# A change to a kernel

A Trainium2 kernel in raw Bass. Each change is traced through the code before it is run; then its result is given, and at the end why.

## The inputs

From the reference program:

~~~python
D_MODEL = 1024
BATCH = 1
SEQ = 256
DEPTH = 2
DEC_BATCH = 8
DEC_SEQ = 8
PAST_LEN = 2048
PAGE_SIZE = 128
D_MIX = D_MODEL
D_SSD = D_MIX // 2
SSD_HEAD_DIM = 64
N_SSD_HEADS = D_SSD // SSD_HEAD_DIM
N_SSD_GROUPS = 2
SSD_HEADS_PER_GROUP = N_SSD_HEADS // N_SSD_GROUPS
D_STATE = 128
CONV_W = 4
CONV_DIM = D_SSD + 2 * N_SSD_GROUPS * D_STATE
D_ATTN = D_MIX - D_SSD
HEAD_DIM = 64
N_Q_HEADS = D_ATTN // HEAD_DIM
N_KV_HEADS = 2
Q_PER_KV = N_Q_HEADS // N_KV_HEADS
KV_DIM = N_KV_HEADS * HEAD_DIM
WINDOW = 128
BLOCK = 128
ROPE_THETA = 10000.0
N_META = 16
META_PAD = (-N_META) % BLOCK
IN_DIM = D_SSD + CONV_DIM + N_SSD_HEADS + D_ATTN + 2 * KV_DIM
D_FF = 2816
N_EXPERTS = 8
TOP_K = 2
MOE_BLOCK = 128
N_DENSE = (DEPTH + 1) // 2
N_MOE = DEPTH // 2
EPS = 1e-6
NEG = -1e30
ATTN_SCALE = HEAD_DIM ** -0.5
kernel_name = 'hymba_ssd_swa_sink_moe_step'
~~~

The reference program's inputs, by name, type and shape:

~~~text
x_prompt: float32 [1, 256, 1024]
x_sample: float32 [8, 8, 1024]
state_ssm: float32 [2, 8, 8, 64, 128]
state_conv: float32 [2, 8, 3, 1024]
cache_meta_k: float32 [2, 8, 16, 2, 64]
cache_meta_v: float32 [2, 8, 16, 2, 64]
cache_win_k: float32 [2, 8, 128, 2, 64]
cache_win_v: float32 [2, 8, 128, 2, 64]
meta_tokens: float32 [16, 1024]
norm_mix_w: float32 [2, 1024]
w_in: float32 [2, 1024, 2312]
conv_w: float32 [2, 4, 1024]
conv_b: float32 [2, 1024]
dt_bias: float32 [2, 8]
a_log: float32 [2, 8]
d_skip: float32 [2, 8]
ssd_norm_w: float32 [2, 512]
q_norm_w: float32 [2, 64]
k_norm_w: float32 [2, 64]
sinks: float32 [2, 8]
attn_norm_w: float32 [2, 512]
w_out: float32 [2, 1024, 1024]
norm_ffn_w: float32 [2, 1024]
w_gate: float32 [1, 1024, 2816]
w_up: float32 [1, 1024, 2816]
w_down: float32 [1, 2816, 1024]
w_router: float32 [1, 1024, 8]
moe_w_gate: float32 [1, 8, 1024, 2816]
moe_w_up: float32 [1, 8, 1024, 2816]
moe_w_down: float32 [1, 8, 2816, 1024]
~~~

## The kernel

This version passes the check below. Parts that the changes do not touch are left out, as marked.

~~~python
from contextlib import ExitStack
import numpy as np
import concourse.bass as bass
from concourse import mybir
F32 = mybir.dt.float32
U32 = mybir.dt.uint32
I32 = mybir.dt.int32
ALU = mybir.AluOpType
ACT = mybir.ActivationFunctionType
AX = mybir.AxisListType
D = 1024
DK = D // 128
# ... lines 13 to 16 left out
NT = NP + SB * ST
TILES = ((0, 128), (128, 128), (256, NT - 256))
# ... lines 19 to 56 left out
R_MIX, R_FFN, R_CW, R_CB, R_SSD, R_ATT = 0, 8, 16, 48, 56, 60
def constants():
# ... lines 59 to 65 left out
    parts = {"ident": np.eye(128, dtype=np.float32)}
    parts["upper"] = np.concatenate([rows(upper[a:a + n, UPPER[i][0]:]) for i, (a, n) in enumerate(TILES)], 1)
    parts["lower"] = np.concatenate([rows(lower[a:a + n, :LOWER[i]]) for i, (a, n) in enumerate(TILES)], 1)
    parts["halves"] = np.kron(np.eye(2), np.ones((64, 64))).astype(np.float32)
# ... lines 70 to 90 left out
    last = np.concatenate([(j <= i) & (i - j < WIN), np.ones((128, META), bool)], 1)
# ... lines 92 to 96 left out
    parts["batch"] = rows(np.concatenate([np.zeros((NP - 256, SB)), np.kron(np.eye(SB), np.ones((ST, 1)))]).astype(np.float32))
# ... lines 98 to 124 left out
def weight_loads(a, l):
# ... lines 126 to 144 left out
    if l == 0:
# ... lines 146 to 149 left out
        for i in range(DOWN_SLABS):
            loads = []
            for half in range(2):
                mine = [(j, f) for j, (h, f) in enumerate(blocks[4 * i:4 * i + 4]) if h == half]
# ... lines 154 to 160 left out
def hymba_step(nc, a, o):
# ... lines 162 to 164 left out
    for n, loads in enumerate(fixed):
# ... lines 166 to 171 left out
    with scope:
# ... lines 173 to 176 left out
        bank = [scope.enter_context(nc.psum_tensor(f"bank{i}", [128, 512], F32)) for i in range(8)]
# ... lines 178 to 184 left out
        arena = sb("arena", arena_cols)
# ... lines 186 to 189 left out
        xg_rows = nc.dram_tensor("xg_rows", [(PASSES * EXPERTS + 1) * SLOTS, D], F32, kind="Internal").ap()
        y_rows = nc.dram_tensor("y_rows", [(PASSES * EXPERTS + 1) * SLOTS, D], F32, kind="Internal").ap()
# ... lines 192 to 198 left out
        ident, halves, turn, cosT, sinT, iota = (C(x) for x in ("ident", "halves", "turn", "cos", "sin", "iota"))
# ... lines 200 to 205 left out
        def take(n):
            at[0] += n
            assert at[0] <= arena_cols, at[0]
            return arena[:, at[0] - n:at[0]]
# ... lines 210 to 229 left out
        tmp2 = [arena[:, at[0] - 2048 + 1008 * i:at[0] - 2048 + 1008 * (i + 1)].rearrange("p (j t) -> p j t", j=3)
# ... lines 231 to 262 left out
        h0_third = arena[:, at[0]:at[0] + 1024]
# ... lines 264 to 269 left out
        rstd = take(NT)
        rstd_m = take(NT)
        wdt = take(64).rearrange("p (k n) -> p k n", k=DK)
        xtok_in = arena[:, 9 * NT:9 * NT + 3 * D]
        xtok_in = xtok_in.rearrange("p (i n) -> p i n", i=3)
        squares = [arena[:, at9:at9 + DK * NT].rearrange("p (k t) -> p k t", k=DK) for at9 in (9 * NT + DK * RAWC + DK * NPAD, 9 * NT + DK * RAWC)]
        squares = [squares[0], squares[1], squares[0], squares[0]]
        hidT = arena[:, 0:FC * NT].rearrange("p (f t) -> p f t", f=FC)
        HALF = NT // 2
        up_s = arena[:, 7392:7392 + 2 * NT].rearrange("p (c t) -> p c t", c=2)
        gate_s = arena[:, 16888:16888 + 2 * NT].rearrange("p (c t) -> p c t", c=2)
        wsum = [[arena[:, a0 + 512 * i:a0 + 512 * i + 512].rearrange("p (k n) -> p k n", k=4) for i in range(3)] for a0 in (8896, 11464)]
        tsum = [arena[:, a0:a0 + 4 * HALF].rearrange("p (k t) -> p k t", k=4) for a0 in (13000, 15040, 15712)]
        p1, u2, u3, u4 = (arena[:, a0:a0 + HALF] for a0 in (13672, 16384, 16552, 16720))
        PRODUCTS = ((1, 2, 3), (4, 0, 5))
        rstd_f = rstd_m
        hn_tok = arena[:, 0:3072].rearrange("p (i n) -> p i n", i=3)
        x_tok = arena[:, 3072:6144].rearrange("p (i n) -> p i n", i=3)
        hid_ = arena[:, 6144:6144 + FC * SLOTS]
        xg_ = arena[:, 8944:8944 + DK * SLOTS]
        ytok = arena[0:SLOTS, 9840:9840 + D]
        yT = arena[:, 10864:10864 + DK * SLOTS]
        pick = arena[:, 10864:10864 + 3 * SLOTS].rearrange("p (i s) -> p i s", i=3)
        last_pick = arena[:, 11300:11300 + 3 * SLOTS].rearrange("p (i s) -> p i s", i=3)
        last_rows = arena[0:SLOTS, 8608:8608 + NT]
        xrows = arena[0:SLOTS, 13300:13300 + D]
        blank = arena[0:SLOTS, 10440:10440 + D]
        ysum = arena[:, 14400:14400 + 6 * D].rearrange("p (i c n) -> p i c n", i=3, c=2)
        gsil = [arena[:, 11760 + GROUP * SLOTS * i:11760 + GROUP * SLOTS * (i + 1)] for i in range(2)]
        route = arena[:, 12700:13100]
        w_row = arena[:, 14400:14400 + D]
        ranks = arena[:, 13120:13248]
        logitsT = arena[:, 13300:13300 + NT]
        rstd_t = arena[:, 13110:13113]
        def R(i, n=24, w=8):
            return route[:, i:i + n].rearrange("p (i e) -> p i e", e=w)
        sm = [0]
        def little(n):
            sm[0] += n
# ... lines 309 to 314 stand in the diff
        sink_s = [little(2) for _ in range(LAYERS)]
        dtb = [little(8) for _ in range(LAYERS)]
        alog = [little(8) for _ in range(LAYERS)]
        nega = little(8)
        dt = little(24).rearrange("p (i h) -> p i h", i=3)
        dta = little(24).rearrange("p (i h) -> p i h", i=3)
        dw = [little(24) for _ in range(5)]
        cstok = little(24).rearrange("p (i h) -> p i h", i=3)
        wdec = little(24).rearrange("p (i h) -> p i h", i=3)
        sink_c = [little(2) for _ in range(LAYERS)]
        nsink = [little(18) for _ in range(LAYERS)]
        nsink_s = [little(2) for _ in range(LAYERS)]
        nm, es, sums = little(18), little(18), little(18)
        nm_s, es_s, sums_s = little(2), little(2), little(2)
        rstd_y = little(2)
        csrow = rstd[0:8, :]
        ones = sb("ones", 128)
        slab_here = [sem(f"slab_here{i}") for i in range(RING)]
        slab_free = sem("slab_free")
        ident_here, const_here, tokens_here, params_here, small_here, sinks_here = (
            sem(x) for x in ("ident_here", "const_here", "tokens_here", "params_here", "small_here", "sinks_here"))
        conv_rows_here, caches_here, router_here = sem("conv_rows_here"), [sem(f"caches_here{i}") for i in range(2)], sem("router_here")
        h0_here = [sem(f"h0_here{i}") for i in range(4)]
        states_stored, kv_stored, outputs_stored = [sem(f"states_stored{i}") for i in range(2)], sem("kv_stored"), sem("outputs_stored")
        set_up, params_psum = sem("set_up"), sem("params_psum")
        xin_psum, xT_ready = sem("xin_psum"), sem("xT_ready")
        squares_ready, squares_added, sum_psum, rstd_ready, hn_ready = (sem(x) for x in ("squares_ready", "squares_added", "sum_psum", "rstd_ready", "hn_ready"))
        prev_psum, prev_ready = sem("prev_psum"), sem("prev_ready")
        proj_psum, proj_dve, proj_raw, proj_z = sem("proj_psum"), sem("proj_dve"), sem("proj_raw"), sem("proj_z")
        qksq_ready, qksum_psum, qkrstd_ready, qkn_ready, rot_psum, qk_ready = (
# ... lines 345 to 375 left out
        dve_step, act_step = sem("dve_step"), sem("act_step")
# ... lines 377 to 385 left out
        def _(sp):
            xp, xs, mt = a["x_prompt"][0], a["x_sample"].rearrange("b t d -> (b t) d"), a["meta_tokens"]
            sp.dma_start(xtok_in[0:META, 0, :], mt).then_inc(tokens_here, 16)
            sp.dma_start(xtok_in[META:128, 0, :], xp[0:112, :]).then_inc(tokens_here, 16)
            sp.dma_start(xtok_in[:, 1, :], xp[112:240, :]).then_inc(tokens_here, 16)
            sp.dma_start(xtok_in[0:16, 2, :], xp[240:256, :]).then_inc(tokens_here, 16)
            sp.dma_start(xtok_in[16:80, 2, :], xs).then_inc(tokens_here, 16)
            for n, loads in enumerate(fixed):
# ... lines 394 to 428 left out
                    e = sp.value_load(crowded[0:1, 1 + RANK_AT[k]:2 + RANK_AT[k]], min_val=0, max_val=EXPERTS - 1)
                else:
                    e = 0
                expert_slabs(k, e, RANK_AT[k + 1] if k < EXPERTS - 1 else None)
            fullest = sp.value_load(crowded[0:1, 0:1], min_val=0, max_val=8 * NT)
            yp, ys = o["y_prompt"][0], o["y_sample"].rearrange("b t d -> (b t) d")
            def outputs(done):
                sp.wait_ge(summed, done + 1)
                sp.dma_start(yp[0:112, :], x_tok[META:128, 0, :]).then_inc(tokens_stored, 16)
                sp.wait_ge(summed, done + 2)
                sp.dma_start(yp[112:240, :], x_tok[:, 1, :]).then_inc(tokens_stored, 16)
                sp.wait_ge(summed, done + 3)
                sp.dma_start(yp[240:256, :], x_tok[0:16, 2, :]).then_inc(tokens_stored, 16)
                sp.dma_start(ys, x_tok[16:80, 2, :]).then_inc(tokens_stored, 16)
            outputs(0)
            sp.wait_ge(tokens_stored, 16 * 4)
            with sp.If(fullest > 0):
                expert_rows(EXPERTS - 1, EXPERTS)
                with sp.Fori(1, PASSES) as b:
                    with sp.Fori(0, EXPERTS) as e:
                        expert_slabs(b * EXPERTS + e, e, b * EXPERTS + e + 1)
                outputs(3)
                sp.wait_ge(tokens_stored, 16 * 8)
        @block.gpsimd
        def _(pool):
            pool.memset(ones[:, :], 1.0).then_inc(set_up, 1)
            pool.memset(small[:, :], 0.0).then_inc(set_up, 1)
            pool.wait_ge(set_up, 2)
            pool.memset(eps, EPS).then_inc(set_up, 1)
            with nc.allow_non_contiguous_dma(reason="small tables"):
# ... lines 459 to 465 stand in the diff
                def sample_caches(l, half):
                    bs = slice(4 * half, 4 * half + 4)
                    pool.dma_start(winK[half], a["cache_win_k"][l, bs].rearrange("b w g d -> w b (g d)")).then_inc(caches_here[half], 16)
                    pool.dma_start(winV[half], a["cache_win_v"][l, bs].rearrange("b w g d -> w b (g d)")).then_inc(caches_here[half], 16)
                def meta_caches(l):
                    pool.dma_start(metK[:, :], a["cache_meta_k"][l].rearrange("b w g d -> (b w) (g d)")).then_inc(caches_here[0], 16)
                    pool.dma_start(metV[:, :, :], a["cache_meta_v"][l].rearrange("(h b) w g d -> (b w) h (g d)", h=2)).then_inc(caches_here[0], 16)
                def load_conv_rows(l):
                    pool.dma_start(conv_rows[0:24, :], a["state_conv"][l].rearrange("b r n -> (b r) n")).then_inc(conv_rows_here, 16)
                def load_tables(l):
                    for g in range(2):
                        half = slice(64 * g, 64 * g + 64)
                        pool.dma_start(qkw[2 * l][half, :], a["k_norm_w"][l].rearrange("(d o) -> d o", o=1)).then_inc(small_here, 16)
                        pool.dma_start(qkw[2 * l + 1][half, :], a["q_norm_w"][l].rearrange("(d o) -> d o", o=1)).then_inc(small_here, 16)
                        pool.dma_start(dskip[l][half, :], a["d_skip"][l][g:8:2].partition_broadcast(64)).then_inc(small_here, 16)
                    pool.dma_start(sinks[l], a["sinks"][l].partition_broadcast(128)).then_inc(small_here, 16)
                    pool.dma_start(dtb[l], a["dt_bias"][l].partition_broadcast(128)).then_inc(small_here, 16)
                    pool.dma_start(alog[l], a["a_log"][l].partition_broadcast(128)).then_inc(small_here, 16)
                load_conv_rows(0)
                pool.wait_ge(set_up, 3)
                pool.wait_ge(xin_psum, 4)
                load_tables(0)
                pool.wait_ge(proj_psum, 1)
                for l in range(LAYERS):
                    if l:
                        pool.wait_ge(hid_ready, 1)
                        load_conv_rows(l)
                        pool.wait_ge(small_here, 16 * 9 * l)
                        load_tables(l)
                        pool.memset(blank[:, :], 0.0).then_inc(set_up, 1)
                        pool.wait_ge(set_up, 4)
# ... lines 497 to 560 left out
                for i, (t0, n) in enumerate(TILES):
# ... lines 562 to 571 left out
                def rows_back(rows, paced=False):
                    for i, (t0, n) in enumerate(TILES):
# ... lines 574 to 584 left out
                with pool.If(fullest > 0):
                    with pool.Fori(1, PASSES) as b:
                        with pool.Fori(0, EXPERTS) as e:
                            expert_rows(b * EXPERTS + e, b * EXPERTS + e, b * EXPERTS + e - 1)
                    pool.wait_ge(placed, 5)
                    rows_back(more_of)
                    for i in range(3):
                        pool.wait_ge(y_here[i], 64)
            pool.wait_ge(outputs_stored, 16 * LAYERS * (2 + 2 * (3 + SB)))
            pool.wait_ge(kv_stored, 32 * LAYERS)
            for i in range(2):
                pool.wait_ge(states_stored[i], 64 * LAYERS)
        @block.tensor
        def _(pe):
            mm = nc.tensor.matmul
            owed = [0]
            def pay(ins):
                if owed[0]:
                    ins.then_inc(slab_free, 1)
                    owed[0] -= 1
                return ins
            def half_rows(i, half):
                t0, n = TILES[i]
                where = bank[((2, 5, 4), (6, 1, 2))[half][i]]
                for k in range(4 * half, 4 * half + 4):
                    ins = nc.tensor.transpose(where[0:n, 128 * (k % 4):128 * (k % 4) + 128], xT[:, k, t0:t0 + n], ident)
                ins.then_inc(xtok_psum, 1)
            def norm_sums(n):
                first = FOLDED[n]
# ... lines 614 to 620 stand in the diff
                i.then_inc(sum_psum, 1)
            pe.wait_ge(ident_here, 16)
            pe.wait_ge(set_up, 3)
            pe.wait_ge(tokens_here, 80)
            for k in range(DK):
                if k >= 4:
                    pe.wait_ge(xT_ready, k - 3)
                for i, (t0, n) in enumerate(TILES):
                    ins = nc.tensor.transpose(bank[1 + k % 4][:, t0:t0 + n], xtok_in[0:n, i, 128 * k:128 * k + 128], ident[0:n, 0:n])
                ins.then_inc(xin_psum, 1)
            pe.wait_ge(params_here, 16 * 7 * LAYERS)
# ... lines 632 to 643 stand in the diff
                        ins = mm(out, w[:, k, c0:c0 + 128], hnT[:, k, :], start=(k == 0), stop=(k == DK - 1))
                        if k < DK - 1:
                            pay(ins)
                    return ins
                def sl(n):
                    return slab(s0 + n).rearrange("p (k n) -> p k n", k=DK)
                wait_slab(pe, s0)
                vdt = slab(s0)[:, 0:DK * 136].rearrange("p (k n) -> p k n", k=DK)
                for i, (t0, n) in enumerate(TILES):
                    for k in range(DK):
                        if i == 0:
                            pe.wait_ge(hn_ready, 8 * 2 * l + k + 1)
                        ins = mm(bank[1][0:n, 136 * i:136 * i + 136], hnT[:, k, t0:t0 + n], vdt[:, k, :], start=(k == 0), stop=(k == DK - 1))
                ins.then_inc(proj_psum, 1)
                owed[0] += 1
                wait_slab(pe, s0 + 1)
                column_chunk(bank[2][:, 0:NT], slab(s0 + 1)[:, 0:DK * 128].rearrange("p (k n) -> p k n", k=DK), 0).then_inc(proj_psum, 1)
                owed[0] += 1
                for c in range(4):
                    if c >= 2:
                        pe.wait_ge(proj_dve, 7 * l + (2 if c == 2 else 3))
                    for k in range(DK):
                        if c == 0 and k % 4 == 0:
                            wait_slab(pe, s0 + 2 + k // 4)
                        w = slab(s0 + 2 + k // 4).rearrange("p (k n) -> p k n", k=4)[:, k % 4, :]
                        for g in range(2):
                            ins = mm(bank[1 + (2 + c) % 4][64 * g:64 * g + 64, 0:NT], w[:, 256 * g + 64 * c:256 * g + 64 * c + 64], hnT[:, k, :], start=(k == 0), stop=(k == DK - 1))
                        if k < DK - 1:
                            pay(ins)
                    ins.then_inc(proj_psum, 1)
# ... lines 674 to 702 left out
                def running_sums():
                    pe.wait_ge(dt_dve, 3 * (l + 1))
                    for i, (t0, n) in enumerate(TILES):
                        mm(bank[6][0:8, UPPER[i][0]:NT], dta[0:n, i, :], upper[0:n, UOFF[i]:UOFF[i] + NT - t0], start=(i == 0), stop=(i == 2), skip_group_check=True)
                    for j, (j0, nj) in enumerate(TILES):
                        for i in range(j + 1):
                            n = TILES[i][1]
                            c0 = UOFF[i] + j0 - UPPER[i][0]
                            mm(bank[5][0:nj, 8 * j:8 * j + 8], upper[0:n, c0:c0 + nj], dta[0:n, i, :], start=(i == 0), stop=(i == j))
                    for j, (j0, nj) in enumerate(TILES):
                        for i in range(j, 3):
                            n = TILES[i][1]
# ... lines 715 to 717 left out
                def key_rows():
                    pe.wait_ge(qk_ready, 5 * l + 1)
                    for i, (t0, n) in enumerate(TILES):
                        ins = nc.tensor.transpose(bank[7][0:n, 128 * i:128 * i + 128], qk[:, 0, t0:t0 + n], ident)
# ... lines 722 to 737 left out
                def turn_probs(hd):
                    P, T = probs_of[hd % 2], bank[5 + hd % 2]
                    pe.wait_ge(exp_ready, 8 * l + hd + 1)
                    nc.tensor.transpose(T[:, 0:128], P[:, 0:128], ident)
                    nc.tensor.transpose(T[:, 128:256], P[:, 128:256], ident)
                    nc.tensor.transpose(T[:, 256:384], P[:, 256:384], ident).then_inc(probT_psum, 1)
# ... lines 744 to 763 left out
                def turn_last_probs():
                    pe.wait_ge(c_exp_ready, l + 1)
                    wait_probT(7)
                    for g in range(2):
                        ins = nc.tensor.transpose(bank[6][:, 128 * g:128 * g + 128], cprob[:, g, 0:128], ident)
                    ins.then_inc(c_probT_psum, 1)
                    pe.wait_ge(s_KT_ready, 2 * l + 1)
                    for g in range(2):
                        nc.tensor.transpose(bank[5][0:16, 256 * g:256 * g + 128], cprob[:, g, 128:144], ident)
                        ins = nc.tensor.transpose(bank[5][0:16, 256 * g + 128:256 * g + 256], cprob[:, g, 144:160], ident)
# ... lines 774 to 784 left out
                def meta_keys():
                    pe.wait_ge(caches_here[0], 64 * (l + 1))
                    pe.wait_ge(qkrstd_ready, 5 * (l + 1))
                    nc.tensor.transpose(bank[3][:, 0:128], metK[:, :], ident).then_inc(keys_psum, 1)
                def window_keys(half):
# ... lines 790 to 794 left out
                    for b in range(4):
                        ins = nc.tensor.transpose(bank[5 + half][:, 128 * b:128 * b + 128], winK[half][:, b, :], ident)
# ... lines 797 to 815 left out
                def turn_sample_probs(half):
# ... lines 817 to 827 left out
                    for g in range(2):
                        nc.tensor.transpose(T[:, 128 * g:128 * g + 128], sprob[:, g, win:win + 128], ident)
                        nc.tensor.transpose(U[0:80, 128 * g:128 * g + 128], sprob[:, g, new:new + 80], ident)
                        ins = nc.tensor.transpose(U[0:64, 256 + 128 * g:384 + 128 * g], sprob[:, g, met:met + 64], ident)
                    ins.then_inc(s_probT_psum, 1)
                def turn_tails(half):
# ... lines 834 to 838 left out
                    for k in range(4 * half, 4 * half + 4):
                        ins = nc.tensor.transpose(bank[7][0:27, 128 * (k % 4):128 * (k % 4) + 128], tail_cols[:, k, :], ident)
# ... lines 841 to 896 left out
                def token_rows(out, chunks, i):
                    t0, n = TILES[i]
                    for c, k in enumerate(chunks):
                        ins = nc.tensor.transpose(out[0:n, 128 * c:128 * c + 128], xbc[:, k, t0:t0 + n], ident)
                    return ins
                def pairs_of_tokens(g):
                    for j, (j0, nj) in enumerate(TILES):
# ... lines 904 to 906 left out
                def states_turned(pr):
# ... lines 908 to 911 left out
                    for b in range(SB):
                        ins = nc.tensor.transpose(bank[(2, 7)[b // 4]][:, 128 * (b % 4):128 * (b % 4) + 128], h0[pr][:, b, :], ident)
# ... lines 914 to 928 left out
                def outputs_of_pair(pr):
# ... lines 930 to 933 left out
                    for hh in range(2):
                        h = 2 * pr + hh
                        pe.wait_ge(M_ready, 8 * l + h + 1)
                        for j, (j0, nj) in enumerate(TILES):
# ... lines 938 to 957 left out
                def group_sums(g):
                    pe.wait_ge(mixsq_ready, 3 * l + 2 + g)
                    for c in range(2):
                        ins = mm(bank[1][:, 0:NT], ones[:, :], group_squares[:, c, :], start=(c == 0), stop=(c == 1))
# ... lines 962 to 993 left out
                for i in range(2):
                    pe.wait_ge(tok_ready, 5 * l + 3 + i)
                    for c in range(4):
                        ins = nc.tensor.transpose(bank[(1, 7)[i]][:, 128 * c:128 * c + 128], ytile[i][:, 128 * c:128 * c + 128], ident)
                    ins.then_inc(yturn_psum, 1)
                nc.tensor.transpose(bank[0][:, 256:384], yrest, ident).then_inc(yturn_psum, 1)
# ... lines 1000 to 1003 left out
                for c in range(4):
                    ins = mm(bank[6][:, 0:80], ones[:, :], att_squares[:, c, :], start=(c == 0), stop=(c == 3))
# ... lines 1006 to 1069 left out
                if l:
# ... lines 1071 to 1076 left out
                    for i, (t0, n) in enumerate(TILES):
                        ins = mm(bank[7][0:n, 8 * i:8 * i + 8], logitsT[:, t0:t0 + n], C("expert"), start=True, stop=True)
                    ins.then_inc(logit_psum, 1)
                pe.wait_ge(xT_ready, 8 + 16 * l + 7)
                norm_sums(2 * l + 1)
# ... lines 1082 to 1132 left out
            for j in range(3):
                nj = TILES[j][1]
                for i in range(j, 3):
                    n = TILES[i][1]
                    after = lower[0:n, LOFF[1] + 128:LOFF[1] + 128 + nj] if i == j else ones[0:n, 0:nj]
                    ins = mm(bank[7][0:nj, 32 + 8 * j:40 + 8 * j], after, m[0:n, i, :], start=(i == j), stop=(i == 2))
            ins.then_inc(count_psum, 1)
            pe.wait_ge(rstd_ready, 4)
            for i, (t0, n) in enumerate(TILES):
                ins = mm(bank[0][0:n, 400 + i:401 + i], rstd_f[0:1, t0:t0 + n], ones[0:1, 0:1], start=True, stop=True)
            ins.then_inc(count_psum, 1)
            half_rows(0, 1)
            for i in range(3):
                n = TILES[i][1]
                ins = mm(bank[3][:, 0:8], ones[0:n, :], m[0:n, i, :], start=(i == 0), stop=(i == 2))
# ... lines 1148 to 1152 left out
            for c in range(DK):
# ... lines 1154 to 1157 left out
                for i, (t0, n) in enumerate(TILES):
# ... lines 1159 to 1164 left out
            def turn_rows(k, rows):
                pe.wait_ge(xrows_here, 16 * k + 16)
                for c in range(DK):
                    ins = nc.tensor.transpose(bank[c // 4][:, rows * (c % 4):rows * (c % 4) + rows], xrows[0:rows, 128 * c:128 * c + 128], ident[0:rows, 0:rows])
# ... lines 1169 to 1172 left out
            def expert_pass(k, rows, rows_next, first=False):
# ... lines 1174 to 1200 left out
                if first:
                    pe.wait_ge(last_picked, 1)
                    for i, (t0, n) in enumerate(TILES):
                        ins = nc.tensor.transpose(bank[0][0:ROWS_AT[-1], t0:t0 + n], last_pick[0:n, i, 0:ROWS_AT[-1]], ident[0:n, 0:n])
# ... lines 1205 to 1229 left out
                for c in range(DK):
                    ins = nc.tensor.transpose(bank[(2, 7)[c // 4]][0:rows, 128 * (c % 4):128 * (c % 4) + 128], yT[:, rows * c:rows * c + rows], ident)
# ... lines 1232 to 1239 left out
            for i, (t0, n) in enumerate(TILES):
                for half in range(2):
                    mm(bank[(3, 4, 5, 6, 2, 7)[2 * i + half]][0:n, :], last_rows[0:ROWS_AT[-1], t0:t0 + n], ytok[0:ROWS_AT[-1], 512 * half:512 * half + 512], start=True, stop=True).then_inc(last_psum, 1)
# ... lines 1243 to 1252 left out
        def _(act):
            step = [0]
            def link(ins):
                step[0] += 1
                ins.then_inc(act_step, 1)
                act.wait_ge(act_step, step[0])
            f = nc.scalar.activation
            def exp_and_ln():
                nc.scalar.preload_act_table_set("natural_log_exp_and_others")
            def silu_table():
                nc.scalar.preload_act_table(ACT.Silu)
            with nc.allow_non_contiguous_dma(reason="small tables"):
                act.dma_start(ident, a["const"][:, 0:128]).then_inc(ident_here, 16)
                prow = conv_[:, 128:256]
                for l in range(LAYERS):
                    r = PARAM_ROWS * l
                    def row(r0, n, src):
                        act.dma_start(prow[r + r0:r + r0 + n, :], src).then_inc(params_here, 16)
                    row(R_MIX, 8, a["norm_mix_w"][l].rearrange("(k p) -> k p", p=128))
                    row(R_FFN, 8, a["norm_ffn_w"][l].rearrange("(k p) -> k p", p=128))
                    row(R_CW, 32, a["conv_w"][l].rearrange("w (k p) -> (w k) p", p=128))
                    row(R_CB, 8, a["conv_b"][l].rearrange("(k p) -> k p", p=128))
                    row(R_SSD, 4, a["ssd_norm_w"][l].rearrange("(k p) -> k p", p=128))
                    for g in range(2):
                        act.dma_start(prow[r + R_ATT:r + R_ATT + 4, 64 * g:64 * g + 64],
                                       a["attn_norm_w"][l][256 * g:256 * g + 256].rearrange("(c d) -> c d", d=64)).then_inc(params_here, 16)
            def half_rows(i, half):
                act.wait_ge(xtok_psum, 3 * half + i + 1)
                n = TILES[i][1]
                f(x_tok[0:n, i, 512 * half:512 * half + 512], bank[((2, 5, 4), (6, 1, 2))[half][i]][0:n, :], ACT.Copy).then_inc(xtok_act, 1)
            def norm(n, out):
                for k in range(DK):
                    act.wait_ge(xT_ready, 8 * n + k + 1)
                    f(squares[n][:, k, :], xT[:, k, :], ACT.Square).then_inc(squares_ready, 1)
                if n == 3:
                    half_rows(0, 0)
# ... lines 1289 to 1299 stand in the diff
                        act.wait_ge(decay_exp, 8 * l + 2 * pr)
                    act.dma_start(decay_rows, head_sums_kept[l, 2 * pr:2 * pr + 2].rearrange("h t -> (h t)").partition_broadcast(128)).then_inc(decay_rows_here, 16)
                def squared(n):
                    act.wait_ge(proj_dve, 7 * l + 3 + n)
                    if n >= 2:
                        act.wait_ge(qk_ready, 5 * l + n - 1)
                    f(tmp2[n % 2][:, 0, :], qk[:, n, :], ACT.Square).then_inc(qksq_ready, 1)
                def head_rstd(n):
                    t = tmp2[n % 2][:, 1, :]
                    act.wait_ge(qksum_psum, 5 * l + n + 1)
                    link(f(t, bank[3][:, 0:NT], ACT.Ln, scale=1.0 / 64, bias=eps))
                    f(t, t, ACT.Exp, scale=-0.5).then_inc(qkrstd_ready, 1)
                def raw_chunk(j):
                    act.wait_ge(proj_psum, 18 * l + 7 + j)
                    if j == 0:
                        act.wait_ge(prev_ready, l + 1)
                    src = bank[1 + j % 2]
                    f(raw[:, j, 3:NP + 3], src[:, 0:NP], ACT.Copy)
                    f(raw[:, j, S0:NPAD].rearrange("p (b t) -> p b t", t=ST + 3)[:, :, 3:ST + 3],
                      src[:, NP:NT].rearrange("p (b t) -> p b t", t=ST), ACT.Copy).then_inc(proj_raw, 1)
                    act.wait_ge(proj_raw, 16 * l + 2 * j + 1)
                    p = PARAM_ROWS * l + j
                    f(conv[:, j, 0:NCONV], raw[:, j, 0:NCONV], ACT.Identity, scale=params[:, p + R_CW:p + R_CW + 1],
                      bias=params[:, p + R_CB:p + R_CB + 1]).then_inc(proj_raw, 1)
                def z_chunk(c):
                    act.wait_ge(proj_psum, 18 * l + 15 + c)
                    f(zs[:, c, :], bank[1 + c % 2][:, 0:NT], ACT.Copy if c < 2 else ACT.Silu).then_inc(proj_z, 1)
                def xbc_chunks(k):
                    f(xbc[:, k:k + 2, 0:NP], conv[:, k:k + 2, 0:NP], ACT.Silu)
                    for c in (k, k + 1):
                        ins = f(xbc[:, c, NP:NT].rearrange("p (b t) -> p b t", t=ST), samples_of_conv(conv, c), ACT.Silu)
                    ins.then_inc(xbc_ready, 2)
                def exps(hd):
                    P, n = probs_of[hd % 2], 2 * hd
                    act.wait_ge(negmax_ready, 8 * l + hd + 1)
                    f(P[:, 0:128], P[:, 0:128], ACT.Exp, scale=-1.0, bias=nm[:, n:n + 1], accum_out=sums[:, n:n + 1])
                    f(P[:, 128:384], P[:, 128:384], ACT.Exp, scale=-1.0, bias=nm[:, n + 1:n + 2], accum_out=sums[:, n + 1:n + 2]).then_inc(exp_ready, 1)
                def probsT(hd):
# ... lines 1338 to 1340 left out
                    f(probsT_of[hd % 2][:, :], bank[5 + hd % 2][:, 0:384], ACT.Copy).then_inc(probT_odd, 1)
                def last_exps():
                    act.wait_ge(c_negmax_ready, 2 * l + 1)
                    for g in range(2):
                        ins = f(cprob[:, g, :], cprob[:, g, :], ACT.Exp, scale=-1.0, bias=nm[:, 16 + g:17 + g], accum_out=sums[:, 16 + g:17 + g])
                    ins.then_inc(c_exp_ready, 1)
                    act.wait_ge(c_negmax_ready, 2 * (l + 1))
                    f(es, es, ACT.Exp).then_inc(es_ready, 1)
                def sample_exps(half):
                    act.wait_ge(s_negmax_ready, 2 * l + half + 1)
                    for g in range(2):
                        f(es_s[:, g:g + 1], nm_s[:, g:g + 1], ACT.Exp, bias=sink_s[l][:, g:g + 1])
                        ins = f(sprob[:, g, :], sprob[:, g, :], ACT.Exp, scale=-1.0, bias=nm_s[:, g:g + 1], accum_out=sums_s[:, g:g + 1])
                    ins.then_inc(s_exp_ready, 1)
                def sample_probsT(half):
# ... lines 1356 to 1359 left out
                    f(sprobT_new[0:80, :], bank[5 if half else 0][0:80, 0:256], ACT.Copy)
                    f(sprobT_met, bank[5 if half else 0][0:64, 256:512], ACT.Copy).then_inc(s_probT_act, 1)
                def token_rstd():
                    for i in range(2):
                        act.wait_ge(ytile_ready, 2 * l + i + 1)
                        ins = f(junk, ytile[i], ACT.Square, accum_out=rstd_y[:, i:i + 1])
                        link(ins)
                    link(f(rstd_y, rstd_y, ACT.Ln, scale=1.0 / 512, bias=eps))
                    f(rstd_y, rstd_y, ACT.Exp, scale=-0.5).then_inc(ysq_ready, 1)
                squared(0)
                act.wait_ge(dt_dve, 3 * l + 1)
                f(nega, alog[l], ACT.Exp)
                f(dw[1], dw[1], ACT.Exp, scale=-1.0).then_inc(dt_act, 1)
                for u in range(24):
# ... lines 1374 to 1381 left out
                    if u == 1:
                        act.wait_ge(dt_dve, 3 * l + 2)
                        f(dw[3], dw[2], ACT.Ln).then_inc(dt_act, 1)
# ... lines 1385 to 1388 left out
                    if u == 4:
                        act.wait_ge(cs_psum, l + 1)
                        act.wait_ge(cs_ready, l + 1)
                        f(wdec[:, 0:2, :], bank[5][:, 24:40].rearrange("p (i h) -> p i h", i=2), ACT.Exp)
                        f(wdec[0:80, 2, :], bank[5][0:80, 40:48], ACT.Exp).then_inc(wdec_ready, 1)
# ... lines 1394 to 1396 left out
                    if u == 15:
                        act.wait_ge(s_KT_psum, 2 * l + 1)
                        f(winKT, bank[5][:, :], ACT.Copy).then_inc(s_KT_ready, 1)
                    if u == 16:
                        act.wait_ge(c_probT_psum, 2 * l + 2)
                        f(cprobT_few, bank[5][0:16, :], ACT.Copy).then_inc(c_few_ready, 1)
# ... lines 1403 to 1424 left out
                def decays(pr):
                    if pr >= 2:
                        act.wait_ge(ypair_psum, 4 * l + pr - 1)
                    for hh in range(2):
# ... lines 1429 to 1431 left out
                        for j, (i0, ni) in enumerate(PAIRS):
                            ins = f(E[:, POFF[j]:POFF[j] + ni], R[:, i0:i0 + ni], ACT.Relu, scale=-1.0, bias=cstok[:, j, h:h + 1])
                        step[0] += 1
                        ins.then_inc(act_step, 1)
                        f(grow[pr % 2][:, hh, :], R[:, NP:NT], ACT.Exp)
                        f(carry[64 * hh:64 * hh + 64, pr, :], R[64 * hh:64 * hh + 64, NP + 7:NT:8], ACT.Exp)
                        act.wait_ge(act_step, step[0])
                        f(E[:, 0:PCOLS], E[:, 0:PCOLS], ACT.Exp, scale=-1.0).then_inc(decay_exp, 1)
                def states_turned(pr):
# ... lines 1441 to 1443 left out
                    f(h0T[pr % 2][:, 0:4, :], bank[2][:, :].rearrange("p (b n) -> p b n", b=4), ACT.Copy).then_inc(h0T_act, 1)
                def group_norm(g):
                    act.wait_ge(y_ready, 8 * l + 4 * (g + 1))
                    act.wait_ge(mixsum_psum, 3 * l + 1 + g)
                    f(group_squares, mixT[:, 2 * g:2 * g + 2, :], ACT.Square).then_inc(mixsq_ready, 1)
                    act.wait_ge(mixsum_psum, 3 * l + 2 + g)
                    act.wait_ge(mix_ready, 8 * l + 4 + 2 * g)
                    link(f(rstd_m, bank[1][:, 0:NT], ACT.Ln, scale=1.0 / 256, bias=eps))
                    f(rstd_m, rstd_m, ACT.Exp, scale=-0.5).then_inc(mixrstd_ready, 1)
# ... lines 1453 to 1455 left out
                f(att_squares, mixT[:, 4:8, 256:NT], ACT.Square).then_inc(mixsq_ready, 1)
                states_turned(0)
                act.wait_ge(mixsum_psum, 3 * l + 1)
                link(f(rstd_m[:, 0:80], bank[6][:, 0:80], ACT.Ln, scale=1.0 / 512, bias=eps))
                f(rstd_m[:, 0:80], rstd_m[:, 0:80], ACT.Exp, scale=-0.5).then_inc(mixrstd_ready, 1)
# ... lines 1461 to 1472 left out
                norm(2 * l + 1, rstd_f)
# ... lines 1474 to 1481 left out
            f(R(96, 3, 1)[:, :, 0], R(96, 3, 1)[:, :, 0], ACT.Exp).then_inc(gates_exp, 1)
            def rows_turned(k, rows):
                act.wait_ge(xg_psum, 2 * k + 5)
                f(xg_[:, 0:4 * rows], bank[0][:, 0:4 * rows], ACT.Copy).then_inc(xg_ready, 1)
            def expert_pass(k, rows, rows_next):
# ... lines 1487 to 1492 left out
                f(yT[:, 0:4 * rows], bank[5][:, 0:4 * rows], ACT.Copy).then_inc(yT_ready, 1)
                if rows_next:
                    rows_turned(k, rows_next)
                act.wait_ge(y_psum, 2 * k + 1)
                f(ytok[0:rows, 0:512], bank[2][0:rows, :], ACT.Copy).then_inc(ytok_ready, 1)
            silu_table()
            for c in range(DK):
                act.wait_ge(xg_psum, c // 2 + 1)
                p = PARAM_ROWS + R_FFN + c
                ins = f(xg_[:, ROWS_AT[0] * c:ROWS_AT[0] * c + ROWS_AT[0]], bank[(0, 5, 4, 3)[c // 2]][:, ROWS_AT[0] * (c % 2):ROWS_AT[0] * (c % 2) + ROWS_AT[0]], ACT.Identity, scale=params[:, p:p + 1])
            ins.then_inc(xg_ready, 2)
            for k in range(EXPERTS):
                expert_pass(k, ROWS_AT[k], ROWS_AT[k + 1] if k < EXPERTS - 1 else 0)
            act.wait_ge(placed, 3)
            fullest = act.value_load(crowded[0:1, 0:1], min_val=0, max_val=8 * NT)
            with act.If(fullest > 0):
                rows_turned(EXPERTS - 1, SLOTS)
                with act.Fori(1, PASSES) as b:
                    with act.Fori(0, EXPERTS) as e:
                        expert_pass(b * EXPERTS + e, SLOTS, SLOTS)
        @block.vector
        def _(dve):
            v = nc.vector
            step = [0]
            def link(ins):
                step[0] += 1
                ins.then_inc(dve_step, 1)
                dve.wait_ge(dve_step, step[0])
            dve.wait_ge(set_up, 3)
            for k in range(DK):
                dve.wait_ge(xin_psum, k + 1)
                v.tensor_copy(xT[:, k, :], bank[1 + k % 4][:, 0:NT]).then_inc(xT_ready, 1)
# ... lines 1525 to 1531 stand in the diff
                                           op0=ALU.mult, op1=ALU.mult).then_inc(hn_ready, 1)
            for l in range(LAYERS):
                P0 = PARAM_ROWS * l
                if l:
# ... lines 1536 to 1547 stand in the diff
                vdt = bank[1][:, 0:3 * 136].rearrange("p (i n) -> p i n", i=3)
                v.tensor_copy(vtok[:, 0:2, :], vdt[:, 0:2, 0:128])
                v.tensor_copy(vtok[0:80, 2, :], vdt[0:80, 2, 0:128]).then_inc(proj_dve, 1)
                raw_dt = dw[0]
                v3 = [w.rearrange("p (i h) -> p i h", i=3) for w in dw]
                v.tensor_tensor(v3[0][:, 0:2, :], vdt[:, 0:2, 128:136], bc(dtb[l], 1, 2), ALU.add)
                v.tensor_tensor(v3[0][0:80, 2, :], vdt[0:80, 2, 128:136], dtb[l][0:80, :], ALU.add).then_inc(proj_dve, 1)
                dve.wait_ge(proj_dve, 7 * l + 2)
                link(v.tensor_scalar(dw[1], raw_dt, -1.0, None, ALU.mult))
                v.tensor_tensor(dw[1], dw[1], raw_dt, ALU.max).then_inc(dt_dve, 1)
                for n in range(5):
                    dve.wait_ge(proj_psum, 18 * l + 2 + n)
                    v.tensor_copy(qk[:, n, :], bank[1 + (1 + n) % 4][:, 0:NT]).then_inc(proj_dve, 1)
                def softplus():
                    dve.wait_ge(dt_dve, 3 * l + 2)
                    link(v.tensor_scalar(dw[4], dw[2], -1.0, 1e-30, ALU.add, ALU.max))
                    link(v.reciprocal(dw[4], dw[4]))
                    link(v.tensor_tensor(dw[4], dw[4], dw[1], ALU.mult))
                    dve.wait_ge(dt_act, 2 * (l + 1))
                    link(v.tensor_tensor(dw[4], dw[4], dw[3], ALU.mult))
                    link(v.tensor_scalar(dw[3], dw[2], 1.0, None, ALU.is_equal))
                    link(v.tensor_tensor(dw[3], dw[3], dw[1], ALU.mult))
                    link(v.tensor_tensor(dw[4], dw[4], dw[3], ALU.add))
                    link(v.scalar_tensor_tensor(out=dt.rearrange("p i h -> p (i h)"), in0=raw_dt, scalar=0.0, in1=dw[4], op0=ALU.max, op1=ALU.add))
                    link(v.tensor_tensor(dta, dt, bc(nega, 1, 3), ALU.mult))
                    v.tensor_scalar(dta, dta, -1.0, None, ALU.mult).then_inc(dt_dve, 1)
                def sink_tables():
                    dve.wait_ge(sinks_here, 16 * 20 * (l + 1))
                    for g in range(2):
# ... lines 1577 to 1599 left out
                def masked(hd):
# ... lines 1601 to 1604 left out
                    v.tensor_tensor_reduce(out=P[:, 0:128], in0=S[:, 0:128], in1=C("mask0"), scale=-1.0, scalar=nsink[l][:, n:n + 1],
                                           op0=ALU.add, op1=ALU.min, accum_out=nm[:, n:n + 1])
                    v.tensor_tensor_reduce(out=P[:, 128:384], in0=S[:, 128:384], in1=C("mask1"), scale=-1.0, scalar=nsink[l][:, n + 1:n + 2],
                                           op0=ALU.add, op1=ALU.min, accum_out=nm[:, n + 1:n + 2]).then_inc(negmax_ready, 1)
# ... lines 1609 to 1613 left out
                def last_masked():
                    dve.wait_ge(c_score_psum, l + 1)
                    for g in range(2):
                        ins = v.tensor_tensor_reduce(out=cprob[:, g, :], in0=bank[3 + g][:, 0:160], in1=C("mask_c"), scale=-1.0, scalar=nsink[l][:, 16 + g:17 + g],
                                                     op0=ALU.add, op1=ALU.min, accum_out=nm[:, 16 + g:17 + g])
# ... lines 1619 to 1629 left out
                def sample_masked(half):
# ... lines 1631 to 1636 left out
                    for g in range(2):
                        ins = v.tensor_tensor_reduce(out=sprob[:, g, :], in0=bank[3 + g][:, 0:272], in1=mask, scale=-1.0, scalar=nsink_s[l][:, g:g + 1],
                                                     op0=ALU.add, op1=ALU.min, accum_out=nm_s[:, g:g + 1])
# ... lines 1640 to 1723 left out
                for i, (t0, n) in enumerate(TILES):
# ... lines 1725 to 1727 left out
                def token_pairs(g):
                    dve.wait_ge(cb_psum, 2 * l + g + 1)
                    for j, (j0, nj) in enumerate(TILES):
# ... lines 1731 to 1842 left out
                if l == 0:
# ... lines 1844 to 1888 left out
                    normed(2 * l + 1, l, R_FFN, rstd_f)
# ... lines 1890 to 1911 left out
            link(v.tensor_tensor(route[:, 300:316], ident[:, 0:META], iota[:, 0:META], ALU.mult))
# ... lines 1913 to 1946 left out
            for i, (t0, n) in enumerate(TILES):
# ... lines 1948 to 1989 left out
            for i, (t0, n) in enumerate(TILES):
# ... lines 1991 to 2003 left out
            for i, (t0, n) in enumerate(TILES):
                ins = v.tensor_scalar(last_pick[0:n, i, 0:ROWS_AT[-1]], iota[0:n, 1:ROWS_AT[-1] + 1], slot_last[0:n, i:i + 1], g_last[0:n, i:i + 1], ALU.is_equal, ALU.mult)
            ins.then_inc(last_picked, 1)
            def weighted_rows(i, c, ready):
                n = TILES[i][1]
# ... lines 2009 to 2035 left out
            for i, (t0, n) in enumerate(TILES):
# ... lines 2037 to 2076 left out
    arrays, ins, outs = {}, {}, {}
# ... lines 2078 to 2080 left out
        ins[name] = nc.dram_tensor(f"in_{name}", x.shape, F32, kind="ExternalInput").ap()
# ... lines 2082 to 2088 left out
~~~

## The check

Each version is built for the chip and then run in the instruction-level simulator with its race detector on. The run must end, and the outputs must be finite and agree with the reference within bounds. A version can fail by a data race, a semaphore race, a deadlock, NaN or inf, wrong values, a read of memory that it has not written, or a refusal by the build. The simulator fills memory that was never written with NaN and refuses most reads of bytes that still belong to an earlier tile. The race detector takes semaphore waits and drains, with what follows from them, as order. Queue order serves between TensorE's matmuls and transposes, except in the row-tile case below; on another engine it does not order a compute instruction's write after an earlier compute instruction's read, whatever the distance. It also counts as data races, when nothing orders them, two engines on one PSUM bank and 32-partition quadrant, reads included; two matmuls from different row tiles of one tiling mode into one bank and quadrant; and two Pool instructions in which different Q7 cores both read or both write the same 16 partitions, the cores being counted from each operand's start partition. A wait on an engine's compute instruction covers its earlier compute instructions. Most reads of SBUF or PSUM bytes last written under another tensor's name are refused, padding included.

## Change 1, to the kernel above

~~~diff
--- before.py
+++ after.py
@@ -309,6 +309,8 @@
             assert sm[0] <= 512
             return small[:, sm[0] - n:sm[0]]
         eps = little(1)
+        token_rstd_0 = little(3)
+        token_squares, token_diag = (arena[:, a0:a0 + 3 * n].rearrange("p (i n) -> p i n", i=3) for a0, n in ((8896, D), (11968, 128)))
         qkw = [little(1) for _ in range(4)]
         dskip = [little(4) for _ in range(LAYERS)]
         sinks = [little(8) for _ in range(LAYERS)]
@@ -459,7 +461,7 @@
                 def fold_squares(n):
                     sq = squares[n]
                     for k in range(1, FOLDED[n] + 1):
-                        pool.wait_ge(squares_ready, DK * n + k + 1)
+                        pool.wait_ge(squares_ready, DK * (n - 1) + k + 1)
                         if k > 1:
                             pool.wait_ge(squares_added, sum(FOLDED[:n]) + k - 1)
                         nc.gpsimd.tensor_tensor(sq[:, 0, :], sq[:, 0, :], sq[:, k, :], ALU.add).then_inc(squares_added, 1)
@@ -614,7 +616,7 @@
                 if first:
                     pe.wait_ge(squares_added, sum(FOLDED[:n + 1]))
                 for k in (0, *range(first + 1, DK)):
-                    pe.wait_ge(squares_ready, DK * n + k + 1)
+                    pe.wait_ge(squares_ready, DK * (n - 1) + k + 1)
                     i = mm(bank[0][:, 0:NT], ones[:, :], squares[n][:, k, :], start=(k == 0), stop=(k == DK - 1))
                     if k < DK - 1:
                         pay(i)
@@ -632,12 +634,18 @@
             nc.tensor.transpose(bank[7][:, 0:128], conv_[:, 128:256], ident).then_inc(params_psum, 1)
             for l in range(LAYERS):
                 s0 = FIRST[l]
-                norm_sums(2 * l)
+                if l:
+                    norm_sums(2 * l)
                 pe.wait_ge(conv_rows_here, 16 * (l + 1))
                 pe.wait_ge(xT_ready, 8 if l == 0 else 24)
                 for k in range(DK):
                     ins = nc.tensor.transpose(bank[1][:, 24 * k:24 * k + 24], conv_rows[0:24, 128 * k:128 * k + 128], ident[0:24, 0:24])
                 ins.then_inc(prev_psum, 1)
+                if l == 0:
+                    pe.wait_ge(rstd_ready, 1)
+                    for i, (t0, n) in enumerate(TILES):
+                        ins = mm(bank[0][:, t0:t0 + n], ones[0:n, :], token_diag[0:n, i, 0:n], start=True, stop=True)
+                    ins.then_inc(sum_psum, 1)
                 pe.wait_ge(prev_ready, l + 1)
                 def column_chunk(out, w, c0):
                     for k in range(DK):
@@ -1289,11 +1297,25 @@
                 act.wait_ge(sum_psum, n + 1)
                 link(f(out, bank[0][:, 0:NT], ACT.Ln, scale=1.0 / D, bias=eps))
                 f(out, out, ACT.Exp, scale=-0.5).then_inc(rstd_ready, 1)
+            def norm_of_token_rows():
+                act.wait_ge(set_up, 3)
+                act.wait_ge(ident_here, 16)
+                act.wait_ge(tokens_here, 80)
+                for i, (t0, n) in enumerate(TILES):
+                    ins = f(token_squares[0:n, i, :], xtok_in[0:n, i, :], ACT.Square, accum_out=token_rstd_0[0:n, i:i + 1])
+                link(ins)
+                link(f(token_rstd_0, token_rstd_0, ACT.Ln, scale=1.0 / D, bias=eps))
+                link(f(token_rstd_0, token_rstd_0, ACT.Exp, scale=-0.5))
+                for i, (t0, n) in enumerate(TILES):
+                    ins = f(token_diag[0:n, i, 0:n], ident[0:n, 0:n], ACT.Copy, scale=token_rstd_0[0:n, i:i + 1])
+                ins.then_inc(rstd_ready, 1)
             for l in range(LAYERS):
                 exp_and_ln()
                 if l:
                     act.wait_ge(rows_blank, 32)
-                norm(2 * l, rstd)
+                    norm(2 * l, rstd)
+                else:
+                    norm_of_token_rows()
                 def decay_rows_wanted(pr):
                     act.wait_ge(sums_kept, 16 * (l + 1))
                     if pr:
@@ -1525,7 +1547,10 @@
             dve.wait_ge(params_psum, 1)
             link(v.tensor_copy(params[:, :], bank[7][:, 0:128]))
             def normed(n, l, r0, scale):
-                dve.wait_ge(rstd_ready, n + 1)
+                if n:
+                    dve.wait_ge(rstd_ready, n + 1)
+                else:
+                    dve.wait_ge(sum_psum, 1)
                 for k in range(DK):
                     c = PARAM_ROWS * l + r0 + k
                     v.scalar_tensor_tensor(out=hnT[:, k, :], in0=xT[:, k, :], scalar=params[:, c:c + 1], in1=scale,
@@ -1536,12 +1561,14 @@
                     dve.wait_ge(down_psum, 8)
                     dve.wait_ge(rows_blank, 32)
                 dve.wait_ge(xT_ready, 8 if l == 0 else 24)
+                if l == 0:
+                    dve.wait_ge(rstd_ready, 1)
                 link(v.memset(raw[:, :, 0:3], 0.0))
                 dve.wait_ge(prev_psum, l + 1)
                 for r in range(3):
                     ins = v.tensor_copy(raw[:, :, S0 + r:S0 + r + 78:11], bank[1][:, 0:192].rearrange("p (k b r) -> p k b r", k=DK, r=3)[:, :, :, r])
                     (ins.then_inc(prev_ready, 1) if r == 2 else None)
-                normed(2 * l, l, R_MIX, rstd)
+                normed(2 * l, l, R_MIX, rstd if l else bank[0][:, 0:NT])
                 dve.wait_ge(small_here, 16 * 9 * (l + 1))
                 link(v.tensor_scalar(qkw[2 * l + 1], qkw[2 * l + 1], 0.125, None, ALU.mult))
                 dve.wait_ge(proj_psum, 18 * l + 1)
~~~

### Trace

1. The diff, hunk by hunk.
 - Names: `token_rstd_0` takes 3 columns of `small`; `token_squares` is arena 8896..11968; `token_diag` is arena 11968..12352.
 - Pool `fold_squares`: the `squares_ready` target drops by 8.
 - PE `norm_sums`: the same drop.
 - PE loop: `norm_sums(0)` goes. Three matmuls into bank 0 come after the `prev_psum` transposes, behind `rstd_ready` 1, and increment `sum_psum`.
 - ACT: `norm(0, rstd)` is replaced by `norm_of_token_rows`, using `xtok_in`, `ident`, `eps` and `rstd_ready`.
 - DVE `normed`: n = 0 waits for `sum_psum` 1.
 - DVE loop: `rstd_ready` 1 is awaited before the `raw` memset, and layer 0 takes its scale from `bank[0][:, 0:NT]`.

2. Sizes. NP is 256 + 16 = 272 and NT = 272 + 64 = 336, so the last tile has 80 tokens. `small`: the visible `little` calls, with the new 3, add to 398 columns against the assert at 512. Calls in unseen lines could add to that, but 3 more columns leave a wide margin.

3. Placement. `xtok_in` is 3024..6096, clear of 8896..12352. `prow` lies in `conv_`, whose base is unseen. `squares[0]` starts at 3024 + 8*RAWC + 8*NPAD. NPAD is not printed; `S0 + r + 78:11` suggests 363 columns. Since `prow` must avoid `xtok_in` in the passing code, `squares[0]` plausibly starts near 8896. The new region would then be mostly the old one, plus about 768 columns at its end.
 Does something live occupy 11584..12352? In layer 0's FFN, `wsum` covers 11464..13000 while `hnT` and `xT` are live, so those two are not there. An early DMA such as `conv_rows` or an `h0` load could be; its address or load line is left out. DMAs issued after `pool.wait_ge(proj_psum, 1)` are ordered behind the new accesses by ACT -> `rstd_ready` -> PE -> `sum_psum` -> DVE -> `hn_ready` -> PE -> `proj_psum`.

4. Inputs of the ACT block. `ident` has `ident_here` 16. `tokens_here` 80 is the full count of five DMAs, which write rows 0..127 of tiles 0 and 1 and rows 0..79 of tile 2; reads are `[0:n]`. `eps` and the zeroed `small` have `set_up` 3. Are rows 80..127 of column 2 in `token_rstd_0` unwritten when Ln reads all 128 rows? `pool.memset(small[:, :], 0.0)` wrote them, so Ln sees `eps` and stays finite.

5. ACT order. `link(ins)` waits for the third Square, which covers the first two; Ln and Exp are each linked. The diagonal copies therefore read finished scalars, and `rstd_ready` reaches 1 on the last copy, covering all three. The Trainium skill's ScalarE page allows a `[128,1]` pointer scale with SBUF operands. It also places Copy in every table set. Ln and Exp share the preloaded set, and Square was used in this same phase before.
 Does a leftover value enter the sum? `rstd_y` is reused per layer with the same `accum_out` form and no clearing visible, and here the column starts at zero anyway.

6. Matmul values. `ones[0:n, :]` has n rows by 128 columns; `token_diag[0:n, i, 0:n]` is n by n. The product at [p, t] is the sum over rows of the diagonal, namely rstd of token t0 + t on all 128 partitions. For tiles 0, 1 and 2 the outputs are columns 0..127, 128..255 and 256..335, 1344 bytes in one bank. Each has `start=True`: as the Trainium skill's PSUM page says, that clears bits and not data, and none of the groups accumulates later, so the earlier columns survive. All operands start at partition 0; K = 80 needs rows beyond 64, so no smaller row tile arises. Off-diagonal zeros times finite scales remain zero.

7. The removed PE block took waits with it: `squares_ready` 1..8, which implied `xT_ready` 8. The transposes into bank 1 still have their own `pe.wait_ge(xT_ready, 8 ...)`, which orders them after DVE's reads of banks 1..4. The removed `pay(i)` calls found `owed` at 0, so `slab_free` is unchanged.

8. `xtok_in` against `raw`. ACT now reads `xtok_in` late, and `link(v.memset(raw[:, :, 0:3], 0.0))` starts at the overlapping arena address. The added `dve.wait_ge(rstd_ready, 1)` stands before it, and the Square reads precede that increment. The `raw` copies follow. ACT's own later `raw_chunk` writes come after the linked Squares.

9. Bank 0. DVE reads it in eight `scalar_tensor_tensor` instructions, with `in0=xT` in SBUF, so there is one PSUM tensor input, as the VectorE rule demands. The reads start after `sum_psum` 1, which is on the third matmul and covers the others. Could PE overwrite bank 0 during them? The vdt loop at i = 0 waits for `hn_ready` 1, 2, ..., 8 before anything later on PE, so all eight reads are over. During them PE writes bank 1 only. No printed ACT access to bank 0 falls there.

10. Counts. `squares_ready`: n = 1 makes 1..8 and waits 8*0+k+1 = 1..8; n = 2 waits 9..16; n = 3 waits 17..24. `FOLDED[0]` must be 0: pool reaches the loop only after `proj_psum` 1, which in the old code needed `norm_sums(0)`, and no fold for n = 0 stands before it. Hence `squares_added` sums do not move. `sum_psum` goes to 1 here, and `norm(1)` awaits 2. `rstd_ready` is 1 here, then 2, 3, 4 for `normed(1)` and the rest, including PE's wait for 4. Any `squares_ready` wait in unseen lines is not visible; all printed ones moved.

11. Cycle. ACT needs only loads and `set_up`. DVE needs `xT_ready` 8, `rstd_ready` 1 and `prev_psum` 1; PE gives `prev_psum` before it waits for `rstd_ready`. PE then gives `sum_psum` before waiting for `prev_ready`. DVE gives `prev_ready` with no need of `sum_psum`. No circle closes.

12. The old `rstd` at layer 0. Printed readers were only `normed(0)`. `csrow = rstd[0:8, :]` is its alias and has its own later writer. Layer 1 still writes `rstd` through `norm(2, rstd)`. ACT's lost `xT_ready` waits matter little: `squared(0)` has `proj_dve`, and `norm(1)` waits for `xT_ready` 9 and up.

13. Weighing. No printed line yields a fault. The riskiest new access among the printed lines is ACT's late read of `xtok_in` under the `raw` memset, closed by `dve.wait_ge(rstd_ready, 1)`. The remaining doubt is an early occupant of arena 11584..12352, which would show as a data race. The forecast is a pass.

Verdict before the run: it passes the check (chance of passing: 83 in 100).

### Result

The version passed the check. It also gave the right result on a Trainium2 chip.

## Why change 1 passed

A near version failed with a data race:

~~~text
RaceCondition: Single-core race (core 0)
WRITE(arena) without proper synchronization with prior op READ(arena) which is Activation instruction #17, but this WRITE is only synchronized with Activation instructions through #0.
Prior Instruction I-17997 : ACT Activation out=[dt.float32@arena_set+9920:[[20736, 128], [1, 1024]], dt.float32@small_set+2:[[512, 128], [1, 1]]] in=[dt.float32@arena_set+4048:[[20736, 128], [1, 1024]], 0, 1, 0] func=ActivationFunctionType.Square 
Current Instruction I-19009 : DVE Memset wait:S[xT_ready]>=8 out=[dt.float32@arena_set+3024:[[20736, 128], [371, 8], [1, 3]]] mode=Const constant=0  update:S[dve_step]++1
~~~

From that version to this one:

~~~diff
--- before.py
+++ after.py
@@ -1562,4 +1562,6 @@
                     dve.wait_ge(rows_blank, 32)
                 dve.wait_ge(xT_ready, 8 if l == 0 else 24)
+                if l == 0:
+                    dve.wait_ge(rstd_ready, 1)
                 link(v.memset(raw[:, :, 0:3], 0.0))
                 dve.wait_ge(prev_psum, l + 1)
~~~

The weakest place is the layer 0 write of `raw[:, :, 0:3]`. `raw` starts at arena column 3024, where `xtok_in` also starts. Before the change the printed reads of `xtok_in` were PE's transposes, and `xT_ready` 8 covered them: each DVE copy follows its transposes through `xin_psum`. Now `norm_of_token_rows` reads the same bytes on ACT, which `xT_ready` says nothing about.

The added `dve.wait_ge(rstd_ready, 1)` closes this. Its increment sits on the last `token_diag` copy, after `link(ins)` has waited for the third Square, and a wait on an engine's compute instruction covers its earlier compute instructions.

The near version lacks only that wait. Its message names the i = 1 Square, reading from 3024 + 1024 = 4048 and writing to 8896 + 1024 = 9920, against the DVE Memset at 3024 with row stride 371, whose only printed wait is `S[xT_ready]>=8`. Memset rows 3 and 5, for example, start at columns 4137 and 4879, inside that Square's input 4048..5072. The deciding rule, semaphore waits as order between engines, comes from the check and the message. The Trainium skill's overview also calls unsynchronised access to the same memory by independent engines a real hazard; the near version on a chip is not run.

The trace in hindsight. The forecast was right. Step 8 decided it: it found ACT's late reads under the `raw` memset and the wait that covers them, the pair the near version's message names. Step 3 left the start of `squares[0]` as plausible; with the message's stride 371 and the step's 363 columns it is 3024 + 2968 + 2904 = 8896 exactly, so 768 columns are new. That step's early occupant of 11584..12352 rested on left-out lines; the pass shows no reported race there. Step 10 inferred `FOLDED[0]` as 0 and could not see every `squares_ready` wait; the pass leaves no deadlock from either.

To carry over. When a reduction moves to another engine and reads an input buffer directly, find the first later write over those bytes and check that it waits for the new reader, not only for the old one.
